# A change to a kernel

A Trainium2 kernel in raw Bass. Each change is traced through the code before it is run; then its result is given, and at the end why.

## The inputs

From the reference program:

~~~python
D_MODEL = 1024
BATCH = 1
SEQ = 512
DEPTH = 2
GRID_W = 64
CTX_LEN = 256
HEAD_DIM = 64
D_MIX = D_MODEL
D_MLSTM = D_MIX // 2
D_NA = D_MIX - D_MLSTM
H_MLSTM = D_MLSTM // HEAD_DIM
H_NA = D_NA // HEAD_DIM
N_GATE = 4 * H_MLSTM
D_IN = 4 * D_MLSTM + 3 * D_NA + N_GATE
MLSTM_CHUNK = 64
NA_ROWS_MAX = 8
NA_COLS = 16
D_FF = 4 * D_MODEL
N_MOD = 6
ROPE_BASE = 10000.0
EPS = 1e-6
F_BIAS_LO = 3.0
F_BIAS_HI = 6.0
N_A_LAYERS = DEPTH // 2
N_B_LAYERS = DEPTH - N_A_LAYERS
LRU_WIDTH = D_MODEL
LRU_BLOCKS = 8
LRU_BLOCK_W = LRU_WIDTH // LRU_BLOCKS
CONV_WIDTH = 4
LRU_C = 8.0
HEAD_DIM_2 = 128
Q_HEADS = D_MODEL // HEAD_DIM_2
KV_HEADS = 2
Q_PER_KV = Q_HEADS // KV_HEADS
DILATION_GROUPS = ((128, 1), (512, 4), (2048, 16))
N_GROUPS = len(DILATION_GROUPS)
ATT_BLOCK = 128
ROPE_DIM = HEAD_DIM_2 // 4
ROPE_THETA = 500000.0
FFN_HIDDEN = -(-8 * D_MODEL // (3 * 256)) * 256
NEG_INF = -1e30
_drawn_inputs = setup_inputs
def setup_inputs(seed=0):
    out = dict(first_inputs(seed))
    for name, value in second_inputs(seed + 1).items():
        if name != "x":
            out[name + "_2"] = value
    return out
def setup_inputs(seed=0):
    import zlib
    import numpy as np
    out = dict(_drawn_inputs(seed))
    spreads = {}
    factors = {'norm1_g': 4.801,
     'mlstm_norm_g': 8.0,
     'rpb': 8.0,
     'norm2_g': 3.442,
     'a_gate_a_b_2': 8.0,
     'a_gate_x_b_2': 8.0,
     'kv_norm_2': 5.385,
     'k_norm_2': 8.0,
     'b_norm_2': 8.0,
     'b_q_norm_2': 8.0,
     'b_ffn_norm_2': 7.402}
    for name, (base, spread) in spreads.items():
        noise = np.random.default_rng([zlib.crc32(name.encode()), seed]).standard_normal(out[name].shape)
        drawn = base * np.exp(spread * noise) if base else spread * noise
        out[name] = jnp.asarray(drawn.astype(out[name].dtype))
    for name, factor in factors.items():
        out[name] = (out[name] * factor).astype(out[name].dtype)
    return out
~~~

## The kernel

This version passes the check below. Parts that the changes do not touch are left out, as marked.

~~~python
from contextlib import ExitStack
from dataclasses import dataclass
import numpy as np
import concourse.bass as bass
from concourse import mybir
F32 = mybir.dt.float32
I32 = mybir.dt.int32
ALU = mybir.AluOpType
ACT = mybir.ActivationFunctionType
AX_X = mybir.AxisListType.X
P = 128
D = 1024
DT = D // P
SEQ, CTX = 512, 256
TOK = CTX + SEQ
CT, XT, TT = CTX // P, SEQ // P, TOK // P
DEPTH = 2
HD = 64
NH = 8
DFF = 4096
FT = DFF // P
ROWS, COLS, WIN = 8, 64, 16
# ... lines 23 to 28 left out
DIL = 4
ROPE2 = 32
# ... lines 31 to 40 left out
def _place_vectors():
    at = 0
    for name, n in [("b_ada0", 48), ("b_ada1", 48), ("norm1_0", 8), ("norm1_1", 8), ("norm2_0", 8), ("norm2_1", 8),
                    ("mnorm0", 4), ("mnorm1", 4), ("final_g", 8), ("a_norm", 8),
                    ("conv_w", 32), ("conv_b", 8), ("ga_b", 8), ("gx_b", 8), ("lam", 8), ("a_ffn", 8), ("kv_norm", 8),
# ... lines 46 to 49 left out
NVEC = _place_vectors()
CON = {"ident": 0, "perm": 128, "cos": 256, "sin": 768, "colmask": 1280, "sign2": 1408, "invf": 1440, "tri": 1441}
# ... lines 52 to 58 stand in the diff
    kind: str
    wide: bool
# ... lines 61 to 84 left out
Y = [Stage("y", True, 14, 0, 0, 0, 0, 16, 0, 1), Stage("y", False, 64, 36, 2, 0, 0, 16, 1, 3)]
# ... lines 86 to 88 left out
YB, SW1 = Stage("y", False, 164, 122, 7, 0, 0, -1, 2, 7), Stage("gated", False, 168, 126, 8, 43, 64, -1, 3, 8)
# ... lines 90 to 94 left out
        self.slot = self.unit = self.fast = 0
# ... lines 96 to 101 left out
class Own:
    def __init__(self, eng, sem):
        self.eng, self.sem, self.n = eng, sem, 0
# ... lines 105 to 107 left out
    def wait(self):
        if self.n:
            self.eng.wait_ge(self.sem, self.n)
def build(nc, xin, wall, wada, cvec, wgate, wlru, vec, bgate, con, mask2, rpb, pos, out, negd):
    with ExitStack() as ctx:
        sem_n = [0]
        def sem(name):
            sem_n[0] += 1
            return ctx.enter_context(nc.semaphore(name))
# ... lines 117 to 119 left out
        H_ = sb("H", DT * TOK)
# ... lines 121 to 137 left out
        small = sb("small", 512)
# ... lines 139 to 142 left out
        psum = ctx.enter_context(nc.psum_tensor("psum", [P, 8 * 512], F32))
        X = X_[:].rearrange("p (k t) -> p k t", k=DT)
        H = H_[:].rearrange("p (k t) -> p k t", k=DT)
        ident = con_s[:, 0:128]
        perm = con_s[:, 128:256]
        cos_t = con_s[:, 256:768]
# ... lines 149 to 153 left out
        def bank(b, n=512, parts=P):
            return psum[0:parts, b * 512:b * 512 + n]
        def v(name, k=0, n=1):
            return vec_s[:, VEC[name][0] + k:VEC[name][0] + k + n]
# ... lines 158 to 167 left out
        VM = region(12288, TT, NH, HD + 1)
        OM = region(15408, TT, 512)
        VN = region(18480, TT, 512)
        HS = region(21552, 4, TT, P)
        SQ = region(3072, 4, TT, P)
# ... lines 173 to 188 left out
        ROT = [B_[0:ROPE2, 16384 + 512 * i:16896 + 512 * i] for i in range(3)]
        GB = [B_[:, 20504 + 512 * b:21016 + 512 * b] for b in range(2)]
        HKP = region(18432, DT, SEQ)
        Y2 = region(18432, DIL, D)
# ... lines 193 to 196 left out
        VW = S_[:, 0:1560].rearrange("p (t i w) -> p t i w", t=TT, i=2)
# ... lines 198 to 214 left out
        acc_free = [sem(f"acc_free{p}") for p in range(2)]
# ... lines 216 to 264 left out
        ln_cent = sem("ln_cent")
        ln_sq = sem("ln_sq")
        ln_var = sem("ln_var")
# ... lines 268 to 273 stand in the diff
        nP = sem("na_exp")
        nN = sem("na_normed")
# ... lines 276 to 301 left out
        hid_last = sem("hid_last")
        hid_mixed = sem("hid_mixed")
# ... lines 304 to 310 stand in the diff
        lru_exp = sem("lru_exp")
        lru_v = sem("lru_v")
# ... lines 313 to 321 stand in the diff
        q_cols = sem("q_columns")
        q_cols_out = sem("q_columns_copied")
# ... lines 324 to 373 left out
        sq_part = [num_b, aT, eT]
        def sum_tiles(n):
# ... lines 376 to 387 stand in the diff
            if u < FIRST_UNITS:
                at = (2, 6)[u // 2] * 512 + u % 2 * CTX
                return psum[:, at:at + CTX]
            return bank(2, CTX)
        def rotation(pt):
            return {27: 0, 29: 1, 31: 2, 33: 3, 42: 4, 44: 5, 46: 6, 48: 7}.get(pt)
        def rotated(r):
            return KM[:, r, CTX:TOK] if r < 4 else QM[:, r - 4, CTX:TOK]
# ... lines 396 to 443 left out
        def _(sp):
# ... lines 445 to 457 left out
            def load_weights(l, u):
                p, tl, n, t0 = unit_parts(l, u)
# ... lines 460 to 519 left out
        def _(pe):
# ... lines 521 to 528 left out
            def wait_acc():
                n = w.earlier_units()
                if n is not None:
                    pe.wait_ge(acc_free[w.unit % 2], n)
            def wait_ctx():
                if w.unit:
                    pe.wait_ge(acc_free[(w.unit - 1) % 2], (w.unit + 1) // 2)
# ... lines 536 to 959 left out
            def na_attention(l):
# ... lines 961 to 1017 left out
                for u in range(len(units)):
# ... lines 1019 to 1021 left out
                        values(u - 1)
# ... lines 1023 to 1040 stand in the diff
                ctx_on = l == 0
                norm(2 * l)
                xq, cq = x_of(H), c_of(H)
                if l == 0:
                    first_units()
                for s in range(0 if l else 2, 14):
# ... lines 1047 to 1050 left out
                    if s in (8, 9, 12, 13):
                        project_tokens(lambda k, t: H[:, k, t * P:(t + 1) * P], ctx_on or s < 10, after, middle)
                    else:
                        need_c = ctx_on or s not in (0, 3, 10, 11)
# ... lines 1055 to 1067 stand in the diff
            def lru_gates(i):
                if i == 0:
# ... lines 1070 to 1073 left out
                for g in range(2):
                    mm = pe.matmul(bank(4 + 2 * (i % 2) + g), LW[:, i, g, :], XC[:, i, :], start=True, stop=True)
# ... lines 1076 to 1079 left out
            for p in range(2):
                pe.wait_ge(acc_free[p], w.unit // 2)
            fast_stage(YA, lambda h, k: pe.wait_ge(hr_ready, 4 * h + k + 1))
# ... lines 1083 to 1086 left out
            def group_sums(g):
                for i in sum_group(g):
                    if i < 6:
                        pe.wait_ge(acc_free[i % 2], (u_k + i) // 2 + 1)
# ... lines 1091 to 1123 left out
            for p in range(2):
                pe.wait_ge(acc_free[p], w.unit // 2)
# ... lines 1126 to 1132 left out
                    spread_key_norm(2 * x - 5)
            fast_stage(HEADS, lambda h, k: pe.wait_ge(hq_ready, 4 * h + k + 1), between_heads)
# ... lines 1135 to 1144 stand in the diff
        @block.scalar
        def _(act):
# ... lines 1147 to 1149 left out
            def copy_unit(dst, scale, with_ctx, columns):
                half(w.unit % 2)
                if with_ctx:
                    act.activation(dst[:, 0:CTX], acc_ctx(w.unit), ACT.Copy, scale=scale)
                to, src = dst[:, CTX:TOK], acc(w.unit)
                if columns:
                    to, src = by_column(to), by_row(src)
                act.activation(to, src, ACT.Copy, scale=scale).then_inc(acc_free[w.unit % 2], 1)
                w.unit += 1
            def fast_stage(st):
                slots, q0 = st.slots(), st.q0
                def copy(q, i):
# ... lines 1162 to 1168 left out
                    act.activation(piece(st, p, q), fast_bank(st, q, b), ACT.Copy).then_inc(copied[i], 1)
# ... lines 1170 to 1173 left out
                for x, (kind, g, s) in enumerate(slots):
# ... lines 1175 to 1187 left out
                    if kind == "heads":
# ... lines 1189 to 1191 left out
                        act.activation(QSQ[(2 * s + 1) % 8][:, 0:256], fast_bank(st, q, 1), ACT.Copy).then_inc(c21_done, 1)
# ... lines 1193 to 1197 left out
                            roots(224, 296)
                    if st.kind == "relu" and kind == "in":
# ... lines 1200 to 1206 stand in the diff
                w.fast += len(slots)
            def copy_tokens(f, dst, func, scale, with_ctx):
                half(w.unit % 2)
                if with_ctx:
                    out_c, shape = dst(f, 1)
                    act.activation(out_c, acc_ctx(w.unit).rearrange(shape[0], **shape[1]), func, scale=scale)
                out_x, shape = dst(CT + 2 * f, 2)
                act.activation(out_x, acc(w.unit).rearrange(shape[0], **shape[1]), func, scale=scale)\
                   .then_inc(acc_free[w.unit % 2], 1)
                w.unit += 1
            def skip(slots, units):
                w.slot += slots
                w.unit += units
            def squares():
                for k in range(DT):
                    act.wait_ge(x_in[k // 2], 16)
                    act.activation(H[:, k, :], X[:, k, :], ACT.Square).then_inc(sq_done, 1)
            def std(n):
                act.wait_ge(ssq_ready, n + 1)
                t = 0 if NORMS[n] else CT
                act.activation(small[:, t:TT], psum[:, 3072 + t:3072 + TT], ACT.Sqrt, bias=eps_t[:, 0:1],
                               scale=1.0 / D).then_inc(std_done, 1)
                if n == 4:
                    act.wait_ge(std2_in, 1)
                    act.activation(small[:, 64 + t:64 + TT], small[:, 58 + t:58 + TT], ACT.Sqrt, bias=eps_t[:, 0:1],
                                   scale=1.0 / D).then_inc(std_done, 1)
# ... lines 1233 to 1243 left out
            def na_exps(l, u):
                units, u0 = na_units(l), NA0[l]
                p, q = units[u]
                for i in range(2):
# ... lines 1248 to 1251 left out
                    for t in range(CT if q == "c" else 1):
                        x = SX[u % 2][:, i, t * CTX:(t + 1) * CTX] if q == "c" else SX[u % 2][:, i, :]
                        c = 4 * (u % 2) + 2 * i + t
                        ins = act.activation(x, x, ACT.Exp, bias=small[:, 192 + c:193 + c], scale=-1.0,
                                             accum_out=small[:, 496 + c:497 + c])
                    ins.then_inc(nP, 1)
            def na_turned(l, u):
# ... lines 1259 to 1262 left out
                act.activation(PTX[:, u % 2, :], psum[:, 2560:3584], ACT.Copy).then_inc(nPTs, 1)
            def na_out(l, u):
# ... lines 1265 to 1267 left out
                src = psum[:, 3584 + 256 * (u % 2):3840 + 256 * (u % 2)]
                if q == "c":
                    act.activation(QN[:, p, 0:CTX], src, ACT.Copy).then_inc(nY, 1)
                    return
                act.wait_ge(nS, u0 + (p + 1) * len(units) // 4)
                y = by_row_grid(QN[:, p, CTX:TOK])
# ... lines 1274 to 1287 stand in the diff
                b = 5 + r if f < 2 else 7
                act.activation(VN[:, 3 * r:3 * r + 3, f * P:(f + 1) * P], bank(b, 3 * P).rearrange("p (t c) -> p t c", c=P), ACT.Copy)\
# ... lines 1290 to 1298 left out
            def unit_exps(l, u):
                p, tl, _, _ = unit_parts(l, u)
                act.wait_ge(w_tri, 8 * l + u + 1)
                for i in range(2):
                    for n, t in enumerate(tl):
                        for d in range(2):
                            x, c = WB[u % 4][:, i, d, n * P:(n + 1) * P], t * 64 + 32 * d + 2 * p + i
                            ins = act.activation(x, x, ACT.Exp, bias=aT[:, c:c + 1])
                    ins.then_inc(w_exp, 1)
            def gate_columns(l):
# ... lines 1309 to 1312 left out
                act.activation(wsT[:], bank(7, TT * 64), ACT.Copy).then_inc(gates_Ts, 1)
            def gate_rows(l):
                act.wait_ge(gates_mm, l + 1)
                for g in range(2):
                    at = slice(64 * g, 64 * g + 64)
                    act.activation(rows[g][:, CTX:TOK], bank(4)[at, :], ACT.Identity, bias=bg[at, l:l + 1])
                    ins = act.activation(rows[g][:, 0:CTX], bank(5, CTX)[at, :], ACT.Identity, bias=bg[at, l:l + 1])
                ins.then_inc(gates_copied, 1)
                act.wait_ge(gate_abs, l + 1)
                act.activation(rows[3], rows[2], ACT.Exp, scale=-1.0).then_inc(gate_exp, 1)
# ... lines 1323 to 1328 left out
            def mixer_point(l, pt):
# ... lines 1330 to 1333 left out
                if pt == 12:
                    gate_exps(l)
# ... lines 1336 to 1342 stand in the diff
                if pt in (23, 25):
                    value_copy(l, (pt - 19) // 2, 0)
# ... lines 1345 to 1352 left out
                    na_exps(l, k)
                if pt in KEYS_TURN:
# ... lines 1355 to 1364 stand in the diff
                    c = u % 2
                    act.activation(Ssb[c][:, 0:512], Ssb[c][:, 0:512], ACT.Exp, bias=small[:, 194 + c:195 + c],
                                   accum_out=small[:, 496 + u % 4:497 + u % 4]).then_inc(aP, 1)
                def turned(u):
                    act.wait_ge(aPT, u + 1)
                    if u >= 2:
                        act.wait_ge(aO, u - 1)
                    act.activation(PTs[u % 2][:, 0:512], bank(4), ACT.Copy).then_inc(aPTs, 1)
                exps(0)
                sum_rows(7)
                for u in range(len(ATTN)):
                    if u + 1 < len(ATTN):
                        exps(u + 1)
                    turned(u)
                    if u == 0:
# ... lines 1380 to 1393 stand in the diff
            for l in range(DEPTH):
                ctx_on = l == 0
                for p in range(2):
                    if l:
                        act.wait_ge(acc_free[p], w.unit // 2)
# ... lines 1399 to 1407 left out
                for s in range(14):
                    for f in range(2):
# ... lines 1410 to 1412 left out
                        if s in (8, 9, 12, 13):
                            def dst(t, n, s=s):
                                if s < 10:
                                    return VM[:, t:t + n, 4 * (s - 8):4 * (s - 8) + 4, 0:HD], ("p (t h d) -> p t h d", dict(t=n, h=4))
                                return OM[:, t:t + n, (s - 12) * 256:(s - 11) * 256], ("p (t c) -> p t c", dict(t=n))
                            if s == 8 and f == 0:
                                act.wait_ge(vm_ones, l + 1)
                            copy_tokens(f, dst, ACT.Copy if s < 10 else ACT.Tanh, 1.0 if s < 10 else 0.5, ctx_on or s < 10)
                        else:
# ... lines 1422 to 1424 left out
                            copy_unit(buf[:, at + f, :], HD ** -0.5 if query else 1.0, ctx_on or not query, s < 6)
                        mixer_point(l, 4 * s + 2 * f + 1)
# ... lines 1427 to 1433 stand in the diff
                fast_stage(MLP[l])
            act.dma_start(LW.rearrange("p k g c -> p (k g c)"), wlru).then_inc(lru_w_in, 16)
            std(4)
            def lru_tile(i):
                act.wait_ge(lru_mm, i + 1)
                b = 4 + 2 * (i % 2)
                act.activation(LA[:, i, :], bank(b), ACT.Tanh, bias=half_b[:, i:i + 1], scale=0.5)
                act.activation(LU[:, i, :], bank(b + 1), ACT.Tanh, bias=half_b[:, 8 + i:9 + i], scale=0.5).then_inc(lru_sig, 1)
# ... lines 1442 to 1446 left out
                act.activation(T2[i % 4], LA[:, i, :], ACT.Tanh, bias=back, scale=back).then_inc(lru_exp, 1)
            def lru_roots(t):
                act.wait_ge(lru_v, 4 * t + 4)
                x = XC[:, 4 * t:4 * t + 4, :]
                act.activation(x, x, ACT.Sqrt).then_inc(lru_sqrt, 1)
            def gelu_tanh(i):
                act.wait_ge(gelu_in, i + 1)
                act.activation(GB[i % 2], GB[i % 2], ACT.Tanh, scale=GELU_C).then_inc(gelu_sig, 1)
            for u in range(2 * DT):
                half(u % 2)
                src = acc(w.unit)
                if u < DT:
                    act.activation(XB[:, u, CONV - 1:CONV - 1 + SEQ], src, ACT.Copy)
                    act.activation(XC[:, u, :], src, ACT.Identity, bias=v("conv_b", u), scale=v("conv_w", 24 + u))\
                       .then_inc(acc_free[w.unit % 2], 1)
# ... lines 1462 to 1487 left out
            def query_head(q, s, f):
# ... lines 1489 to 1491 left out
                act.activation(QSQ[i % 8], QSQ[i % 8], ACT.Square).then_inc(q_squared, 1)
            def sum_rows(g):
# ... lines 1494 to 1496 left out
                act.activation(SUM_ROWS, bank(6), ACT.Copy).then_inc(q_rows, 1)
            def sum_columns(g):
                act.wait_ge(q_cols, g + 1)
                n = len(sum_group(g))
                act.activation(small[:, 200 + 16 * g:200 + 16 * g + 4 * n].rearrange("p (j t) -> p j t", t=XT),
                               bank(7).rearrange("p (t j c) -> p j t c", t=XT, j=4)[:, 0:n, :, 0], ACT.Copy).then_inc(q_cols_out, 1)
                act.wait_ge(q_cols_out, g + 1)
            def roots(c0, c1):
                act.activation(small[:, c0:c1], small[:, c0:c1], ACT.Sqrt, bias=eps_t[:, 0:1], scale=1.0 / P).then_inc(q_std, 1)
            for s in range(3):
# ... lines 1507 to 1510 left out
                w.slot += 1
            for s in range(3):
                for f in range(2):
                    half(f)
                    act.activation(V2[:, s, 2 * f:2 * f + 2, :], acc(w.unit).rearrange("p (t c) -> p t c", t=2),
                                   ACT.Copy).then_inc(acc_free[w.unit % 2], 1)
                    w.unit += 1
                w.slot += 1
# ... lines 1519 to 1527 stand in the diff
        @block.vector
        def _(dve):
# ... lines 1530 to 1533 left out
            def skip(slots, units):
                w.slot += slots
                w.unit += units
            def step(ins):
                own(ins)
                own.wait()
# ... lines 1540 to 1605 left out
            def mix_input(st, ready):
                def minus(i, j, a, b):
                    dve.tensor_tensor(shaped(st, h_mix(st, i, j)), a, b, ALU.subtract).then_inc(mixed_ready, 1)
                h = [[[h_half(st, h_tile(st, half, j), a) for a in range(2)] for j in range(4)] for half in range(2)]
                for j in range(4):
                    ready(0, j)
                    minus(0, j, h[0][j][1], h[0][j][0])
                for j in range(4):
                    ready(1, j)
                    dve.wait_ge(mixed_ready, 16 * st.mix + j + 1)
                    minus(1, j, h[1][j][1], shaped(st, h_mix(st, 0, j)))
                for j in range(4):
                    minus(2, j, h[1][j][1], h[0][j][1])
                for j in range(4):
                    dve.wait_ge(mixed_ready, 16 * st.mix + 4 + j + 1)
                    minus(3, j, h[1][j][0], shaped(st, h_mix(st, 1, j)))
            def mix_hidden_input(st):
                mix_input(st, lambda h, j: dve.wait_ge(h_ready, st.h0 + 4 * h + j + 1))
            def rotary_angles():
                ang, t, _ = ROT
                step(dve.tensor_copy(t, pos_s[0:ROPE2, :]))
                step(dve.tensor_scalar(ang, t, invf, None, ALU.mult))
                step(dve.tensor_scalar(t, ang, 1.0 / (2 * np.pi), MAGIC, ALU.mult, ALU.add))
# ... lines 1629 to 1642 stand in the diff
                parts = [(lambda k, a: X6[:, k, a, :], slice(0, P), 1),
                         (lambda k, a: X6[:, k, 2 + a::2, :], slice(P, n), 0)] if st.wide else \
                        [(lambda k, a: X[:, k, CTX + 256 * a:CTX + 256 * (a + 1)], slice(0, n), 0)]
                def to_x(k, a, c):
                    for x_of, cols, j in parts:
                        x, y = x_of(k, a), c[:, cols]
                        if st.wide and j == 0:
                            y = y.rearrange("p (t c) -> p t c", c=P)
                        if row < 0:
                            ins = dve.tensor_tensor(x, y, x, ALU.add)
                        else:
                            c0 = (k + row) * 2 + j
                            ins = dve.scalar_tensor_tensor(x, y, mod[:, c0:c0 + 1], x, ALU.mult, ALU.add)
                    return ins
                def add_squares(k, a):
# ... lines 1658 to 1660 left out
                    acc = sq_sum[a]
                    dst = (acc if k == 0 else t)[:, 0:n]
                    ins = dve.tensor_tensor(shaped(st, dst), x, x, ALU.mult)
                    if last and st.norm != 4:
                        ins.then_inc(last_squared, 1)
# ... lines 1666 to 1676 left out
                    if k:
                        ins = dve.tensor_tensor(acc[:, 0:n], acc[:, 0:n], t[:, 0:n], ALU.add)
# ... lines 1679 to 1812 left out
            def gates(l):
# ... lines 1814 to 1822 left out
                def spread(cols):
# ... lines 1824 to 1857 left out
            def unit_weights(l, u):
                p, tl, n, t0 = unit_parts(l, u)
# ... lines 1860 to 1865 left out
            def weigh_queries(l, u):
                p, tl, n, t0 = unit_parts(l, u)
# ... lines 1868 to 1870 left out
                dve.tensor_tensor(x, x, QM[:, p, t0:t0 + n].unsqueeze(1).to_broadcast([P, 2, n]), ALU.mult).then_inc(qs_ready, 1)
            def unit_finish(l, u):
                p, tl, _, _ = unit_parts(l, u)
                nt, t0 = len(tl), tl[0]
# ... lines 1875 to 1889 left out
                hs = HS[:, p, t0:t0 + nt, :].rearrange("p t (i c) -> p i t c", i=2)
                nb = rstd_s[:, 0:nx * HD].rearrange("p (i t c) -> p i t c", i=2, t=nt)
                own(dve.tensor_tensor(hs, both[:, :, :, 0, 0:HD], r[:, :, :, 0].unsqueeze(3).to_broadcast([P, 2, nt, HD]),
                                      ALU.mult))
                dve.tensor_tensor(nb, both[:, :, :, 1, 0:HD], r[:, :, :, 1].unsqueeze(3).to_broadcast([P, 2, nt, HD]),
                                  ALU.mult).then_inc(num_read, 1)
# ... lines 1896 to 1936 stand in the diff
                if q != "c":
                    dve.wait_ge(bias_ready, l * NH + 2 * p + 2)
# ... lines 1939 to 1977 left out
            def mixer_point(l, pt):
# ... lines 1979 to 1987 left out
                if pt == 28:
                    dve.wait_ge(kv_turned, 11 * l + 8)
                    dve.memset(VM[:, :, :, HD:HD + 1], 1.0).then_inc(vm_ones, 1)
# ... lines 1991 to 1993 left out
                    unit_finish(l, u - 1)
# ... lines 1995 to 2007 stand in the diff
                    s, c = (u % 2) * 512, u % 2
# ... lines 2009 to 2015 left out
                    for i in (1, 2):
                        a = 344 + (i * 8 + h) * 4 + q
                        c0 = 128 + i * P
                        ins = dve.scalar_tensor_tensor(x[:, c0:c0 + P], psum[:, s + c0:s + c0 + P], small[:, a:a + 1],
# ... lines 2020 to 2022 left out
                    ins.then_inc(aRead, 1)
                    own.wait()
# ... lines 2025 to 2030 left out
                def finish(u):
# ... lines 2032 to 2037 left out
                    dve.tensor_scalar(Y2[:, q, h * P:(h + 1) * P], bank(6 + c, P), r, None, ALU.mult).then_inc(aY, 1)
# ... lines 2039 to 2045 left out
                        query_scales(4, 312, 320)
                for u in (len(ATTN) - 2, len(ATTN) - 1):
# ... lines 2048 to 2054 stand in the diff
                for b, name in ((0, "ga_b"), (8, "gx_b")):
                    step(dve.tensor_scalar(half_b[:, b:b + 8], v(name, 0, 8), 0.5, None, ALU.mult))
# ... lines 2057 to 2063 left out
            for k in range(1, DT):
                dve.wait_ge(sq_done, k + 1)
                ins = dve.tensor_tensor(H[:, 0, :], H[:, 0, :], H[:, k, :], ALU.add)
                if k < DT - 1:
                    step(ins)
            ins.then_inc(sums_made, 1)
            def first_feature(k):
# ... lines 2071 to 2079 left out
                own.wait()
# ... lines 2081 to 2091 left out
            for l in range(DEPTH):
                ctx_on = l == 0
# ... lines 2094 to 2100 left out
                if ctx_on:
                    ring_tiles(0, 6, 4, mod_junk[0])
                for pt in range(NA_FIRST, 56):
# ... lines 2104 to 2116 stand in the diff
                fast_stage(MLP[l])
            norm(4, None)
            step(dve.memset(XB[:, :, 0:CONV - 1], 0.0))
            def conv(u):
                dve.wait_ge(acc_free[u % 2], (w.unit + u) // 2 + 1)
# ... lines 2122 to 2131 left out
            def gelu_cube(i):
                dve.wait_ge(acc_free[i % 2], (w.unit + DT + i) // 2 + 1)
# ... lines 2134 to 2138 left out
            def gated(i):
# ... lines 2140 to 2142 left out
                own.wait()
# ... lines 2144 to 2183 left out
            def scale_key(i):
                dve.wait_ge(k_bc, i + 1)
                dve.wait_ge(q_roped, i + 1)
                dve.tensor_tensor(K2[:, i, :], K2[:, i, :], bank(4 + i % 2), ALU.mult).then_inc(k_normed, 1)
            for i in range(4):
                rotate(i)
            dve.wait_ge(half_done, 2 * (w.slot - w.fast + 4))
# ... lines 2191 to 2194 left out
            mix_input(HEADS, lambda h, j: dve.wait_ge(hq_ready, 4 * h + j + 1))
# ... lines 2196 to 2206 left out
                        scale_key(k)
            fast_stage(HEADS, turn_heads)
# ... lines 2209 to 2218 stand in the diff
            fast_stage(SW1)
            assert (w.slot, w.unit, w.fast) == (N_SLOTS, N_UNITS, N_FAST), (w.slot, w.unit, w.fast)
        @block.gpsimd
        def _(pool):
# ... lines 2223 to 2229 left out
            def mix_weights(st, after=lambda x: None):
                nonlocal mixes
                for x, (kind, g, s) in enumerate(st.slots()):
                    q, slot = st.q0 + x, st.slot0 + x
# ... lines 2234 to 2236 left out
                    s1, s2, s3, s4 = (combos[q % 2][:, i, 0:kt, :] for i in range(4))
                    pool.wait_ge(arrived[r], 16 * (slot // RING + 1))
# ... lines 2239 to 2255 left out
            for l in range(DEPTH):
# ... lines 2257 to 2261 left out
                def weigh_values(p):
                    for f in range(2):
                        par, n = block_unit(l, 8 + p // 2, f)
# ... lines 2265 to 2268 left out
                    for d in range(2):
                        ins = pool.tensor_tensor(VW[:, :, :, 65 * d:65 * d + 65], VM[:, :, 2 * p:2 * p + 2, :],
                                                 ws[:, :, d, 2 * p:2 * p + 2].unsqueeze(3).to_broadcast([P, TT, 2, HD + 1]), ALU.mult)
                    ins.then_inc(vw_ready, 1)
                def add_triangles(u):
                    p, tl, n, t0 = unit_parts(l, u)
                    pool.wait_ge(w_in[u % 4], loaded(l, u))
                    for d in range(2):
                        x = WB[u % 4][:, :, d, 0:n].rearrange("p i (t c) -> p i t c", c=P)
                        ins = pool.tensor_tensor(x, x, tri[d].unsqueeze(1).unsqueeze(1).to_broadcast([P, 2, len(tl), P]), ALU.add)
# ... lines 2279 to 2349 left out
    ang = np.concatenate([(t // COLS).astype(np.float32)[:, None] * inv, (t % COLS).astype(np.float32)[:, None] * inv], 1)
    con[:, 256:768] = np.cos(ang).T[p % (HD // 2)]
    con[:, 768:1280] = np.sin(ang).T[p % (HD // 2)]
    cols = np.arange(COLS)
# ... lines 2354 to 2425 left out
    for name, (at, n) in VEC.items():
# ... lines 2427 to 2456 left out
~~~

## The check

Each version is built for the chip and then run in the instruction-level simulator with its race detector on. The run must end, and the outputs must be finite and agree with the reference within bounds. A version can fail by a data race, a semaphore race, a deadlock, NaN or inf, wrong values, a read of memory that it has not written, or a refusal by the build. The simulator fills memory that was never written with NaN and refuses most reads of bytes that still belong to an earlier tile.

## Change 1, to the kernel above

~~~diff
--- before.py
+++ after.py
@@ -52,7 +52,7 @@
 NCON = 1697
 NMASK2 = DIL * 2 * P + 2 * P
 N_SLOTS = 14 + 4 + 16 + 16 + 14 + 4 + 16 + 16 + 8 + 4 + 22 + 12 + 6 + 12 + 4 + 22 + 12
-N_UNITS = 2 * (28 + 4) + 16 + 12 + 8
+N_UNITS = 2 * 28 + 16 + 12
 GROUPS2 = ((0, 4), (8, 4), (16, 3))
 @dataclass
 class Stage:
@@ -268,6 +268,8 @@
         ln_std = sem("ln_std")
         hs_ready = sem("hs_ready")
         yT_ready = sem("yT_ready")
+        yT_act = sem("yT_copied_by_act")
+        yT_dve = sem("yT_copied_by_dve")
         bias_ready = sem("bias_ready")
         nS = sem("na_scores")
         nMax = sem("na_max")
@@ -304,7 +306,7 @@
         hr_ready = sem("hr_ready")
         hq_ready = sem("hq_ready")
         gelu_done = sem("gelu_done")
-        lam_abs = sem("lam_abs")
+        act_args = sem("arguments_for_act")
         lru_w_in = sem("lru_w_in")
         lru_mm = sem("lru_mm")
         lru_sig = sem("lru_sig")
@@ -313,9 +315,7 @@
         lru_sqrt = sem("lru_sqrt")
         gelu_in = sem("gelu_in")
         gelu_sig = sem("gelu_sig")
-        rope2_r = sem("rope2_r")
         rope2_s = sem("rope2_s")
-        rope2_tab = sem("rope2_tab")
         q_ssq = sem("q_ssq")
         q_squared = sem("q_squared")
         q_rows = sem("q_rows_copied")
@@ -376,12 +376,21 @@
             return [(2 * j + a, a, j) for a in range(2) for j in range(3)] if NORMS[n] else \
                 [(CT + 2 * a + j, a, j) for a in range(2) for j in range(2)]
         CHUNKS = [range(TT), range(CT, TT)]
-        LAYER_UNITS, LAYER_SLOTS = 32, 50
+        LAYER_UNITS, LAYER_SLOTS = 28, 50
         NA_FIRST, KEYS_TURN, STATES, UNITS_FROM = 14, (35, 36, 37), (38, 39, 41, 42), 44
         def block_unit(l, slot, f):
             u = LAYER_UNITS * l + 2 * slot + f
             return u % 2, u // 2 + 1
         FIRST_UNITS = 4
+        YT_B, YT_B_DVE = 6, 2
+        LN_CENTERS, LN_LOTS = ((0, 2), (2, 3), (3, 4)), ((0, 3), (3, 4))
+        def y_turned(i):
+            return bank(3 + i)
+        def y_turned_ctx(i):
+            b, c = (7 if i < 2 else 0), i % 2 * CTX
+            return psum[:, b * 512 + c:b * 512 + c + CTX]
+        def b_turned(i):
+            return bank((4, 5, 6, 7, 3, 2, 0, 4)[i])
         def acc(u, n=512):
             return bank((0, 1, 3, 7)[u] if u < FIRST_UNITS else u % 2, n)
         def acc_ctx(u):
@@ -1023,18 +1032,17 @@
                     turn(u)
                 values(len(units) - 1)
                 pe.wait_ge(nY, NV0[l + 1])
-            def turn_y(srcs, with_ctx, ready=None):
-                for i, src in enumerate(srcs):
-                    wait_acc()
-                    if ready is not None:
-                        ready(i)
-                    for t in [*range(CT, TT), *(range(CT) if with_ctx else [])]:
-                        if t == 0:
-                            wait_ctx()
-                        to = acc_ctx(w.unit)[:, t * P:(t + 1) * P] if t < CT else acc(w.unit)[:, (t - CT) * P:(t - CT + 1) * P]
-                        mm = pe.transpose(to, src(t), ident)
-                    mm.then_inc(yT_ready, 1)
-                    w.unit += 1
+            def turn_y(l, i):
+                for t in [*range(CT, TT), *(range(CT) if l == 0 else [])]:
+                    to = y_turned_ctx(i)[:, t * P:(t + 1) * P] if t < CT else y_turned(i)[:, (t - CT) * P:(t - CT + 1) * P]
+                    mm = pe.transpose(to, HS[:, i, t, :], ident)
+                mm.then_inc(yT_ready, 1)
+            def turn_b(i):
+                if i == 7:
+                    pe.wait_ge(yT_act, YT_B + 1)
+                for t in range(CT, TT):
+                    mm = pe.transpose(b_turned(i)[:, (t - CT) * P:(t - CT + 1) * P], Y2[:, t - CT, i * P:(i + 1) * P], ident)
+                mm.then_inc(yT_ready, 1)
             pe.wait_ge(ones_set, 1)
             pe.wait_ge(consts_in, 48)
             for l in range(DEPTH):
@@ -1055,13 +1063,22 @@
                         project(xq, cq if need_c else None, 16 if s == 0 else None, after, middle)
                     if s == 0:
                         gates(l)
-                turn_y([lambda t, i=i: HS[:, i, t, :] for i in range(4)], ctx_on,
-                       lambda i: pe.wait_ge(hs_ready, 2 * l + i // 2 + 1))
-                for p in range(2):
-                    pe.wait_ge(acc_free[p], w.unit // 2)
                 pe.wait_ge(num_read, 8 * l + 8)
                 pe.wait_ge(nY, NA0[l + 1])
-                fast_stage(Y[l], lambda h, k: None)
+                pe.wait_ge(hs_ready, 3 * l + 1)
+                turn_y(l, 0)
+                turn_y(l, 1)
+                pe.wait_ge(acc_free[0], w.unit // 2)
+                pe.wait_ge(hs_ready, 3 * l + 2)
+                turn_y(l, 2)
+                pe.wait_ge(hs_ready, 3 * l + 3)
+                turn_y(l, 3)
+                pe.wait_ge(acc_free[1], w.unit // 2)
+                def turned(h, k):
+                    if h and k == 0:
+                        pe.wait_ge(yT_act, 3 * l + 3)
+                        pe.wait_ge(yT_dve, l + 1)
+                fast_stage(Y[l], turned)
                 norm(2 * l + 1)
                 fast_stage(MLP[l])
             norm(4)
@@ -1135,10 +1152,13 @@
             pe.wait_ge(k_normed, 6)
             dilated_attention()
             pe.wait_ge(aY, len(ATTN))
-            turn_y([lambda t, i=i: Y2[:, t - CT, i * P:(i + 1) * P] for i in range(DT)], False)
-            for p in range(2):
-                pe.wait_ge(acc_free[p], w.unit // 2)
-            fast_stage(YB, lambda h, k: None)
+            for i in range(DT):
+                turn_b(i)
+            def turned_b(h, k):
+                if k == 0:
+                    pe.wait_ge(yT_act, YT_B + 2 * h + 2)
+                    pe.wait_ge(yT_dve, YT_B_DVE + 2 * h + 2)
+            fast_stage(YB, turned_b)
             norm(7)
             fast_stage(SW1)
             assert (w.slot, w.unit, w.fast) == (N_SLOTS, N_UNITS, N_FAST), (w.slot, w.unit, w.fast)
@@ -1200,7 +1220,7 @@
                         act.wait_ge(prod[4], q + 1)
                         act.activation(hid_half(st, 4 + s, 0), fast_bank(st, q, 1), ACT.Relu).then_inc(c21_done, 1)
                     if st is MLP[1] and x == 5:
-                        act.wait_ge(rope2_r, 1)
+                        act.wait_ge(act_args, 2)
                         act.activation(ROT[2], ROT[0], ACT.Sin, scale=0.5)
                         act.activation(sin_t[0:ROPE2, :], ROT[0], ACT.Sin).then_inc(rope2_s, 1)
                 w.slot += len(slots)
@@ -1274,14 +1294,15 @@
                 for at, n, c in NA_COLUMNS[q]:
                     ins = act.activation(y[:, :, c:c + n // ROWS], by_column(src[:, at:at + n]), ACT.Copy)
                 ins.then_inc(nY, 1)
-            def ln_squares(l, g):
-                act.wait_ge(ln_cent, 2 * l + g + 1)
+            def ln_squares(l, c):
+                x0, x1 = LN_CENTERS[c]
+                act.wait_ge(ln_cent, 3 * l + c + 1)
                 t = 0 if l == 0 else CT
-                act.activation(SQ[:, 2 * g:2 * g + 2, t:TT, :], HS[:, 2 * g:2 * g + 2, t:TT, :], ACT.Square).then_inc(ln_sq, 1)
+                act.activation(SQ[:, x0:x1, t:TT, :], HS[:, x0:x1, t:TT, :], ACT.Square).then_inc(ln_sq, 1)
             def ln_root(l, g):
-                n = 4 * len(CHUNKS[l])
+                n, (x0, x1) = 2 * len(CHUNKS[l]), LN_LOTS[g]
                 act.wait_ge(ln_var, 2 * l + g + 1)
-                act.activation(small[:, 144 + n * g:144 + n * (g + 1)], small[:, 96 + n * g:96 + n * (g + 1)], ACT.Sqrt,
+                act.activation(small[:, 144 + n * x0:144 + n * x1], small[:, 96 + n * x0:96 + n * x1], ACT.Sqrt,
                                bias=eps_t[:, 0:1], scale=1.0 / HD).then_inc(ln_std, 1)
             def value_copy(l, f, r):
                 act.wait_ge(kv_turned, 11 * l + 2 * f + r + 1)
@@ -1336,7 +1357,7 @@
                 if pt == 13:
                     gate_columns(l)
                     if l:
-                        act.wait_ge(lam_abs, 1)
+                        act.wait_ge(act_args, 1)
                         act.activation(small[:, 464:472], small[:, 448:456], ACT.Exp, scale=-1.0).then_inc(opening_acts, 1)
                     for h in (1, 2, 3):
                         load_bias(l, h)
@@ -1355,10 +1376,15 @@
                     key_copy(l, pt - KEYS_TURN[0])
                 if 0 <= u < 8:
                     unit_exps(l, u)
-                if pt in (50, 53):
-                    ln_squares(l, (pt - 50) // 3)
-                if pt in (51, 54):
-                    ln_root(l, (pt - 51) // 3)
+                if pt == 50:
+                    ln_squares(l, 0)
+                if pt == 51:
+                    ln_squares(l, 1)
+                    ln_root(l, 0)
+                if pt == 53:
+                    ln_squares(l, 2)
+                if pt == 54:
+                    ln_root(l, 1)
             def dilated_attention():
                 def exps(u):
                     act.wait_ge(aMax, u + 1)
@@ -1380,14 +1406,16 @@
                         sum_columns(7)
                     if u == 9:
                         roots(312, 320)
-            def turned_y(n0, n, scale, with_ctx, dst):
-                for i in range(n):
-                    act.wait_ge(yT_ready, n0 + i + 1)
-                    if with_ctx:
-                        act.activation(H[:, i, 0:CTX], acc_ctx(w.unit), ACT.Copy, scale=scale(i))
-                    o, src = dst(i, acc(w.unit))
-                    act.activation(o, src, ACT.Copy, scale=scale(i)).then_inc(acc_free[w.unit % 2], 1)
-                    w.unit += 1
+            def turned_y(l):
+                for i in range(3):
+                    act.wait_ge(yT_ready, 4 * l + (2, 2, 4)[i])
+                    if l == 0:
+                        act.activation(H[:, i, 0:CTX], y_turned_ctx(i), ACT.Copy, scale=v(f"mnorm{l}", i))
+                    act.activation(H[:, i, CTX:TOK], y_turned(i), ACT.Copy, scale=v(f"mnorm{l}", i)).then_inc(yT_act, 1)
+            def turned_b(i):
+                act.wait_ge(yT_ready, 8 + i + 1)
+                act.activation(H[:, i, CTX:TOK].rearrange("p (j q) -> p q j", q=DIL),
+                               b_turned(i).rearrange("p (q j) -> p q j", q=DIL), ACT.Copy).then_inc(yT_act, 1)
             act.wait_ge(cb_in, 32)
             act.activation(cb_sig, cb[:], ACT.Sigmoid).then_inc(opening_acts, 1)
             act.wait_ge(ones_set, 1)
@@ -1427,7 +1455,7 @@
                     w.slot += 1
                     if s == (0 if l else 1):
                         gate_rows(l)
-                turned_y(4 * l, 4, lambda i: v(f"mnorm{l}", i), ctx_on, lambda i, s: (H[:, i, CTX:TOK], s))
+                turned_y(l)
                 fast_stage(Y[l])
                 std(2 * l + 1)
                 shifts(2 * l + 1, 24)
@@ -1519,9 +1547,8 @@
             fast_stage(HEADS)
             roots(296, 312)
             dilated_attention()
-            turned_y(8, DT, lambda i: 1.0, False,
-                     lambda i, s: (H[:, i, CTX:TOK].rearrange("p (j q) -> p q j", q=DIL),
-                                   s.rearrange("p (q j) -> p q j", q=DIL)))
+            for i in range(0, DT, 2):
+                turned_b(i)
             fast_stage(YB)
             std(7)
             fast_stage(SW1)
@@ -1629,14 +1656,13 @@
                 step(dve.tensor_scalar(t, t, MAGIC, None, ALU.subtract))
                 for part in PI2:
                     step(dve.scalar_tensor_tensor(ang, t, -part, ang, ALU.mult, ALU.add))
-                dve.tensor_scalar(ang, ang, 3.1415925, -3.1415925, ALU.min, ALU.max).then_inc(rope2_r, 1)
+                dve.tensor_scalar(ang, ang, 3.1415925, -3.1415925, ALU.min, ALU.max).then_inc(act_args, 1)
             def rotary_cosine():
                 dve.wait_ge(rope2_s, 1)
                 s2 = ROT[2]
                 step(dve.tensor_tensor(s2, s2, s2, ALU.mult))
                 step(dve.tensor_scalar(sin_t[0:ROPE2, :], sin_t[0:ROPE2, :], sign2, None, ALU.mult))
-                dve.tensor_scalar(cos_t[0:ROPE2, :], s2, -2.0, 1.0, ALU.mult, ALU.add).then_inc(rope2_tab, 1)
-                dve.wait_ge(rope2_tab, 1)
+                step(dve.tensor_scalar(cos_t[0:ROPE2, :], s2, -2.0, 1.0, ALU.mult, ALU.add))
             def fast_stage(st, between=None):
                 slots, q0, n = st.slots(), st.q0, st.width()
                 row, mod = st.row, mods[st.layer % 2]
@@ -1896,41 +1922,54 @@
                 own.wait()
                 dve.wait_ge(num_read, 8 * l + u + 1)
                 step(dve.tensor_tensor(hs, hs, nb, ALU.add))
-            def norm_lot(l, g):
+            def ln_tiles(l, x0, x1):
                 t0 = 0 if l == 0 else CT
                 nt = TT - t0
-                n4 = nt * NH // 2
-                mean, var, std = (small[:, c + n4 * g:c + n4 * (g + 1)].rearrange("p (x n) -> p x n", x=2) for c in (48, 96, 144))
-                hs = HS.rearrange("p x t (i d) -> p x (t i) d", i=2)[:, 2 * g:2 * g + 2, 2 * t0:, :]
-                sq = SQ.rearrange("p x t (i d) -> p x (t i) d", i=2)[:, 2 * g:2 * g + 2, 2 * t0:, :]
-                return t0, mean, var, std, hs, sq, lambda cols: cols.unsqueeze(3).to_broadcast([P, 2, 2 * nt, HD])
-            def ln_center(l, g):
-                _, mean, _, _, hs, _, spread = norm_lot(l, g)
+                n = 2 * nt
+                mean, var, std = (small[:, c + n * x0:c + n * x1].rearrange("p (x n) -> p x n", x=x1 - x0) for c in (48, 96, 144))
+                hs = HS.rearrange("p x t (i d) -> p x (t i) d", i=2)[:, x0:x1, 2 * t0:, :]
+                sq = SQ.rearrange("p x t (i d) -> p x (t i) d", i=2)[:, x0:x1, 2 * t0:, :]
+                return mean, var, std, hs, sq, lambda cols: cols.unsqueeze(3).to_broadcast([P, x1 - x0, n, HD])
+            def ln_center(l, c):
+                mean, _, _, hs, _, spread = ln_tiles(l, *LN_CENTERS[c])
                 step(dve.tensor_reduce(mean, hs, AX_X, ALU.add))
                 step(dve.tensor_scalar(mean, mean, 1.0 / HD, None, ALU.mult))
                 dve.tensor_tensor(hs, hs, spread(mean), ALU.subtract).then_inc(ln_cent, 1)
             def ln_variance(l, g):
-                _, _, var, _, _, sq, _ = norm_lot(l, g)
-                dve.wait_ge(ln_sq, 2 * l + g + 1)
+                _, var, _, _, sq, _ = ln_tiles(l, *LN_LOTS[g])
+                dve.wait_ge(ln_sq, 3 * l + 2 + g)
                 dve.tensor_reduce(var, sq, AX_X, ALU.add).then_inc(ln_var, 1)
             def ln_scale(l, g):
-                _, _, _, std, hs, _, spread = norm_lot(l, g)
+                _, _, std, hs, _, spread = ln_tiles(l, *LN_LOTS[g])
                 dve.wait_ge(ln_std, 2 * l + g + 1)
                 step(dve.reciprocal(std, std))
                 step(dve.tensor_scalar(std, std, 0.5, None, ALU.mult))
                 step(dve.tensor_tensor(hs, hs, spread(std), ALU.mult))
-            def ln_gate(l, g):
-                t0 = norm_lot(l, g)[0]
+            def gated_in(l, slot, f):
+                par, n = block_unit(l, slot, f)
+                dve.wait_ge(acc_free[par], n)
+            def ln_gate(l, x, t0, t1):
+                return dve.scalar_tensor_tensor(HS[:, x, t0:t1, :], OM[:, t0:t1, x * P:(x + 1) * P], 1.0, HS[:, x, t0:t1, :],
+                                                ALU.add, ALU.mult)
+            def ln_first_gates(l):
                 for f in range(2):
-                    par, n = block_unit(l, 12 + g, f)
-                    dve.wait_ge(acc_free[par], n)
-                for x in (2 * g, 2 * g + 1):
-                    ins = dve.scalar_tensor_tensor(HS[:, x, t0:, :], OM[:, t0:, x * P:(x + 1) * P], 1.0, HS[:, x, t0:, :],
-                                                   ALU.add, ALU.mult)
-                    if x % 2 == 0:
-                        own(ins)
-                ins.then_inc(hs_ready, 1)
+                    gated_in(l, 12, f)
+                own(ln_gate(l, 0, 0 if l == 0 else CT, TT))
+                ln_gate(l, 1, 0 if l == 0 else CT, TT).then_inc(hs_ready, 1)
+            def ln_half_gates(l):
+                gated_in(l, 13, 0)
+                for x in (2, 3):
+                    own(ln_gate(l, x, CT, CT + 2))
+                    if l == 0:
+                        own(ln_gate(l, x, 0, 1))
+            def ln_last_gates(l):
+                gated_in(l, 13, 1)
                 own.wait()
+                for x in (2, 3):
+                    if l == 0:
+                        own(ln_gate(l, x, 1, 2))
+                        own.wait()
+                    ln_gate(l, x, CT + 2, TT).then_inc(hs_ready, 1)
             def na_extremes(l, u):
                 (p, q), u0 = na_units(l)[u], NA0[l]
                 x = SX[u % 2]
@@ -1995,13 +2034,18 @@
                 if 0 <= u < 8:
                     weigh_queries(l, u)
                     unit_weights(l, u)
-                if pt in (49, 52):
-                    ln_center(l, (pt - 49) // 3)
-                if pt in (51, 53):
-                    ln_variance(l, (pt - 51) // 2)
+                if pt in (49, 50):
+                    ln_center(l, pt - 49)
+                if pt == 51:
+                    ln_variance(l, 0)
+                    ln_scale(l, 0)
+                if pt == 52:
+                    ln_center(l, 2)
+                    ln_first_gates(l)
                 if pt == 53:
-                    ln_scale(l, 0)
-                    ln_gate(l, 0)
+                    ln_variance(l, 1)
+                    ln_scale(l, 1)
+                    ln_half_gates(l)
             def dilated_attention():
                 def scores(u):
                     h, q = ATTN[u]
@@ -2048,7 +2092,7 @@
                     finish(u)
             def recurrence_decay():
                 lam = v("lam", 0, 8)
-                dve.scalar_tensor_tensor(small[:, 448:456], lam, -1.0, lam, ALU.mult, ALU.max).then_inc(lam_abs, 1)
+                dve.scalar_tensor_tensor(small[:, 448:456], lam, -1.0, lam, ALU.mult, ALU.max).then_inc(act_args, 1)
                 dve.wait_ge(opening_acts, 2)
                 log_sigmoid(small[:, 440:448], lam, small[:, 464:472], small[:, 472:480], small[:, 480:488], small[:, 488:496])
                 step(dve.tensor_scalar(small[:, 440:448], small[:, 440:448], 4.0, None, ALU.mult))
@@ -2104,13 +2148,19 @@
                     mixer_point(l, pt)
                     if ctx_on and pt == 37:
                         read_modulation(0, MOD_FIRST, MOD_TILES)
-                ln_scale(l, 1)
-                ln_gate(l, 1)
-                skip(14, 32)
+                ln_last_gates(l)
+                skip(14, LAYER_UNITS)
+                dve.wait_ge(yT_ready, 4 * l + 4)
+                if ctx_on:
+                    dve.tensor_scalar(H[:, 3, 0:CTX], y_turned_ctx(3), v("mnorm0", 3), None, ALU.mult)
+                dve.tensor_scalar(H[:, 3, CTX:TOK], y_turned(3), v(f"mnorm{l}", 3), None, ALU.mult).then_inc(yT_dve, 1)
                 dve.wait_ge(nY, NA0[l + 1])
-                for p in range(2):
-                    dve.wait_ge(acc_free[p], w.unit // 2)
-                mix_input(Y[l], lambda h, j: None)
+                def turned(h, j):
+                    if h and j < 3:
+                        dve.wait_ge(yT_act, 3 * l + j + 1)
+                    elif h:
+                        dve.wait_ge(yT_dve, l + 1)
+                mix_input(Y[l], turned)
                 fast_stage(Y[l])
                 norm(2 * l + 1, a2[l])
                 mix_hidden_input(MLP[l])
@@ -2209,10 +2259,17 @@
             query_scales(2, 224, 296)
             dve.wait_ge(mask2_in, 16)
             dilated_attention()
-            skip(0, 8)
-            for p in range(2):
-                dve.wait_ge(acc_free[p], w.unit // 2)
-            mix_input(YB, lambda h, j: None)
+            for i in range(1, DT, 2):
+                dve.wait_ge(yT_ready, 8 + i + 1)
+                dve.tensor_copy(H[:, i, CTX:TOK].rearrange("p (j q) -> p q j", q=DIL),
+                                b_turned(i).rearrange("p (q j) -> p q j", q=DIL)).then_inc(yT_dve, 1)
+            def turned_b(h, j):
+                i = 4 * h + j
+                if i % 2:
+                    dve.wait_ge(yT_dve, YT_B_DVE + i // 2 + 1)
+                else:
+                    dve.wait_ge(yT_act, YT_B + i // 2 + 1)
+            mix_input(YB, turned_b)
             fast_stage(YB)
             norm(7, "b_ffn")
             mix_hidden_input(SW1)
~~~

### Trace

**1. The hunks in order.**
- N_UNITS becomes 2·28+16+12 = 84.
- Semaphores: yT_act, yT_dve and act_args come; lam_abs, rope2_r and rope2_tab go.
- LAYER_UNITS is 28. LN_CENTERS, LN_LOTS and bank maps are added: y_turned in banks 3–6, context parts in banks 7 and 0, b_turned in banks 4,5,6,7,3,2,0,4.
- PE: turn_y and turn_b no longer use units, and Y and YB get callbacks.
- ACT: the sine wait, squares, roots, the lam wait, new points 50–54, and turned_y for three tiles.
- ACT also runs turned_b for the even tiles.
- DVE: the rotary increments, LN in smaller lots, gates split by token half, tile 3 and the odd b tiles copied.
- DVE mix_input now waits tile by tile.

**2. Unit counts.** Each layer has 14 slots with two units each, 28 in all. The turned tiles no longer increment acc_free. At the end of layer 0, PE waits `acc_free[0] >= 14`, then `acc_free[1] >= 14`. For layer 1, `block_unit(1,13,1)` gives u = 55, parity 1, count 28, which is the last increment. The old sum had 4+4+8 turn units, so 100−16 = 84 agrees.

**3. act_args.** ACT waits for 1 before the Exp of small[448:456] and for 2 before the sine. Both increments come from DVE. Can the rotary one come first? ROT starts at B_ 16384, inside OM (15408–18480), which layer 1's gates still read, while ACT needs the lam arguments at pt 13 of layer 1. The calls themselves are left out. That layout puts lam first, and one in-order queue then makes the counts 1 and 2. `rotary_cosine` now uses step(), which waits on the own semaphore, so the table is complete as before.

**4. LN centering and squares.** Units start at pt 44. With two units per tile, finish(3) falls at pt 48, finish(5) at 50 and finish(7) at 52; the text of unit_parts is left out. Center 0 (tiles 0,1) at 49, center 1 (tile 2) at 50 and center 2 (tile 3) at 52 each follow their finishes, whose last add is a step. ACT waits ln_cent 3l+1, 3l+2 and 3l+3. `ln_variance(l,0)` waits ln_sq 3l+2, so tiles 0–2 are squared; lot 1 waits 3l+3. With n = 12 per tile, the mean columns are 48–96, variance 96–144 and std 144–192. They do not overlap. In layer 1, n = 8.

**5. Can these waits form a cycle?** DVE at 51 issues variance 0, then waits ln_std 2l+1 from ACT's pt 51. There ACT runs squares 1 (center from pt 50), then the root, which needs ln_var from the variance already issued. At 53 DVE needs squares 2 from ACT 53 and then the root from ACT 54. Point 54 lies before the copy of unit 27, so ACT reaches it without that unit. An NA wait by ACT at 54 on a DVE point 54 would close a cycle; those placement lines are left out. No printed line closes one.

**6. Gates.** `copy_tokens` for f=0 fills context tile 0 and x tiles CT, CT+1; f=1 fills the other three. ln_half_gates waits unit (13,0) and touches CT:CT+2 and 0:1. ln_last_gates waits (13,1) and touches 1:2 and CT+2:TT. The ranges match. The first gates wait both units of slot 12 and follow scale 0's final step. hs_ready rises once for tiles 0,1, then once for tile 2 and once for tile 3: 3l+1, +2, +3. PE waits exactly these. The half gates finish before the last ones through own.wait().

**7. SQ written earlier.** SQ starts at 3072 with 768 elements per tile. Tile 2's squares move to pt 51. If a mixer tile with the same index lies there, its units 4,5 have been finished and their sums read. Tile 3 is squared only after finish(7). No printed reader remains behind either write.

**8. PE turns of Y.** PE first waits num_read 8l+8 and all nY. That frees bank 7 of na_out and banks 5,6 of unit_finish. Bank 0 receives the context of tiles 2,3 only after `acc_free[0]`. ACT waits yT_ready 4l+2 before tile 0, so bank 7 is not read while PE writes context 1. It waits 4l+4 before tile 2, so PE is done with bank 0.

**9. Readers in bank 0.** In layer 0 ACT reads psum[:, 0:256] for tile 2 and DVE reads psum[:, 256:512] for tile 3. Both wait yT_ready 4, and nothing orders the two reads. The Trainium skill's PSUM page counts read against read by two engines in one bank and quadrant as a collision on silicon. The columns are disjoint and neither access writes, so values and memory ordering are sound in an access race model. Whether the simulator's detector reports a pair of reads is not shown. This is the weak point of the change.

**10. First products of Y.** `turned` waits at h=1 for yT_act 3l+3 and yT_dve l+1, and not at h=0. Are the half-0 tiles the NA ones? h_tile is left out. The nY wait before both consumers and the tile-wise h=1 waits in mix_input agree with NA being half 0. In layer 0 banks 1 and 2 are the only ones without turned data; fast_bank is left out, so the first product's bank cannot be proved.

**11. YB.** Before it, yT_act is 6, yT_dve is 2 and yT_ready is 8. ACT copies i=0,2,4,6 to reach 7..10; DVE copies 1,3,5,7 to reach 3..6. Half 0 needs 8 and 4, half 1 needs 10 and 6. DVE's mix waits 2+i//2+1 for odd tiles and 6+i//2+1 for even ones. Bank 4 is rewritten for i=7 after yT_act 7, the copy of i=0. Each later copy has a bank of its own, so ACT and DVE share none here. PE waits for nothing that these copies depend on later.

**12. Operands.** DVE tensor_scalar and tensor_copy each read one fp32 PSUM input and write SBUF; mnorm is a [P,1] scalar. These are legal. H tile 3 is written after yT_ready 4l+4, which follows PE's projection reads in PE's program order.

**13. Weighing.** Counts, token ranges and bank reuse close. Open are the unordered ACT and DVE reads of bank 0, a possible B, and the hidden half order and fast banks. The riskiest new access is PE's rewrite of bank 4 for i=7, closed by `pe.wait_ge(yT_act, YT_B + 1)`. A pass is the likelier forecast, with a bank conflict as the main alternative.

Verdict before the run: it passes the check (chance of passing: 62 in 100).

### Result

The version failed with a data race.

~~~text
PsumBankConflict: PSUM bank conflict (core 0): Activation READ(psum) and the earlier DVE READ(psum) both use PSUM bank 0, partitions 0-31, and nothing orders them: the earlier instruction is DVE instruction #550 and engine Activation is only synchronized with DVE instructions through #549.
Prior Instruction I-15554 : DVE TensorScalarPtr wait:S[yT_ready]>=4 out=[dt.float32@H_set+2304:[[6144, 128], [1, 256]]] in=[dt.float32@psum_set+256:[[4096, 128], [1, 256]], dt.float32@vec_set+131:[[254, 128], [1, 1]]] op0=AluOpType.mult reverse0=False op1=AluOpType.bypass reverse1=False apply_transpose=False is_tensor_scalar_addr=False is_scalar_tensor_tensor=False is_tensor_tensor_scan=False negate_second_output=False 
Current Instruction I-11822 : ACT Activation wait:S[yT_ready]>=4 out=[dt.float32@H_set+1536:[[6144, 128], [1, 256]]] in=[dt.float32@psum_set:[[4096, 128], [1, 256]], 0, dt.float32@vec_set+130:[[254, 128], [1, 1]], 0] func=ActivationFunctionType.Copy 
~~~

## Trying a fix

Step 9 found it: DVE #550 reads columns 256–511 for `y_turned_ctx(3)`, Activation columns 0–255 for tile 2, both in bank 0 after `yT_ready` 4. The reads need an order; a DVE wait for `yT_act` 3 keeps the split. Layer 1 and `turned_b` share no bank unordered.

~~~diff
--- before.py
+++ after.py
@@ -2153,4 +2153,5 @@
                 dve.wait_ge(yT_ready, 4 * l + 4)
                 if ctx_on:
+                    dve.wait_ge(yT_act, 3)
                     dve.tensor_scalar(H[:, 3, 0:CTX], y_turned_ctx(3), v("mnorm0", 3), None, ALU.mult)
                 dve.tensor_scalar(H[:, 3, CTX:TOK], y_turned(3), v(f"mnorm{l}", 3), None, ALU.mult).then_inc(yT_dve, 1)
~~~

In layer 0 the third `yT_act` increment comes from the x copy of tile 2, after its bank 0 read, so DVE's read now follows it. ACT needs only `yT_ready` 4 for that, never `yT_dve`, so no cycle arises, and no count changes. The remaining risk is a hidden fault: the banks of the first `Y` products, or the reuse of banks in `YB`, rest on left-out lines. A pass is likelier. Chance of passing: 80 in 100.

The patched version passed the check.

The run confirms that one wait orders the two bank 0 reads and closes no cycle; the patched version was not run on a chip. The patch cures the fault. It gives up the overlap, in layer 0, of both of DVE's copies of tile 3 with ACT's copies of tiles 0 to 2. Placing the copy to `H[:, 3, CTX:TOK]` before the wait would keep part of that overlap, but in layer 0 the `yT_dve` increment would then have to move to the context copy, which would come last; that form was not run.

## Why change 1 failed

Two engines may not read one PSUM bank and quadrant unordered, even at disjoint columns: the Trainium skill's PSUM page reports that ScalarE-read with VectorE-read raises `PSUM_COLLISION`, with mostly wrong data, so the fault is real on the chip wherever the two reads overlap in time. Whether they do in this kernel was not tried on a chip. Before the change ACT alone copied every turned tile, so one in-order engine made all these reads.

The trace in hindsight. Step 9 found the exact pair, buffers and waits, then set it aside: "The columns are disjoint and neither access writes, so values and memory ordering are sound in an access race model." That assumed a check that looks only at overlapping bytes, and the run shows that the race detector reports two unordered reads of one bank. The skill page that step 9 had cited, with the equal waits for 4, was reason enough to forecast a failure. Step 13 listed the pair as open and still ranked it below the pass, and it was wrong to name the rewrite of bank 4 as the riskiest new access: that access is ordered, and the reads of bank 0 were not.

Step 5 leaves a possible cycle open because the placement lines are left out; the patched version keeps those waits and passed, so no cycle closes. Step 11 is wrong to say that ACT and DVE share no bank: `b_turned` gives bank 4 both to i=0, which ACT copies, and to i=7, which DVE copies. Those two reads are ordered, because PE waits for `yT_act` 7 before it rewrites the bank and DVE waits for that rewrite. Step 10's open point, the bank of the first product, was reported neither for the failing version nor for the patched version.

To carry over. When a change splits copies out of PSUM between ACT and DVE, list the bank of every read on each engine, and treat two unordered reads of one bank and quadrant as a conflict even at disjoint columns.
